# A change to a kernel

A Trainium2 kernel in Tile. Each change is traced through the code before it is run; then its result is given, and at the end why.

## The inputs

From the reference program:

~~~python
D_MODEL = 1024
BATCH = 1
SEQ = 256
DEPTH = 2
CTX_LEN = 256
GRID_W = 64
N_DIFF_HEADS = 4
DIFF_HEAD_DIM = 64
DIFF_V_DIM = 2 * DIFF_HEAD_DIM
DIFF_WIDTH = N_DIFF_HEADS * DIFF_V_DIM
ROPE_FREQS = DIFF_HEAD_DIM // 4
ROPE_THETA = 10000.0
Q_BLOCK = 128
POOL_WINDOWS = (2, 4, 8, 16)
N_POOL_GROUPS = len(POOL_WINDOWS)
POOL_GROUP_DIM = D_MODEL // 8
POOL_WIDTH = N_POOL_GROUPS * POOL_GROUP_DIM
MIX_WIDTH = DIFF_WIDTH + POOL_WIDTH
MIX_IN_WIDTH = 3 * DIFF_WIDTH + POOL_WIDTH
CONV_WIDTH = 31
CONV_CH = D_MODEL
D_FF = 2816
N_MOD = 9
N_EVEN = (DEPTH + 1) // 2
N_ODD = DEPTH // 2
ALPHA = (2.0 * DEPTH) ** 0.25
BETA = (8.0 * DEPTH) ** -0.25
FFN_HALF = 0.5
LN_EPS = 1e-5
kernel_name = 'hybrid_diffattn_pool_conformer_dit'
_first_inputs = setup_inputs
~~~

The reference program's inputs, by name, type and shape:

~~~text
x: float32 [1, 256, 1024]
c: float32 [1, 1024]
ctx: float32 [1, 256, 1024]
c_ctx: float32 [1024]
w_ada: float32 [2, 1024, 9216]
b_ada: float32 [2, 9216]
ln_g: float32 [2, 3, 1024]
ln_b: float32 [2, 3, 1024]
w_ffn_in: float32 [2, 2, 1024, 5632]
w_ffn_out: float32 [2, 2, 2816, 1024]
w_mix_in: float32 [1, 1024, 2048]
w_mix_out: float32 [1, 1024, 1024]
lam_q1: float32 [1, 64]
lam_k1: float32 [1, 64]
lam_q2: float32 [1, 64]
lam_k2: float32 [1, 64]
subln_g: float32 [1, 128]
w_pool: float32 [1, 4, 128, 128]
pool_scale: float32 [1, 512]
w_c1: float32 [1, 1024, 2048]
b_c1: float32 [1, 2048]
w_dw: float32 [1, 31, 1024]
b_dw: float32 [1, 1024]
conv_ln_g: float32 [1, 1024]
conv_ln_b: float32 [1, 1024]
w_c2: float32 [1, 1024, 1024]
b_c2: float32 [1, 1024]
~~~

## The kernel

This version passes the check below.

~~~python
import math
from contextlib import ExitStack
import concourse.bass as bass
import concourse.tile as tile
from concourse import mybir
from concourse.masks import make_identity
from concourse._compat import with_exitstack
F32 = mybir.dt.float32
F32R = mybir.dt.float32r
AF = mybir.ActivationFunctionType
ALU = mybir.AluOpType
AX = mybir.AxisListType
PSUM = bass.MemoryType.PSUM
P = 128
D = 1024
KT = D // P
SEQ = 256
DFF = 2816
NFF = DFF // P
NH = 4
DEPTH = 2
EPS = 1e-5
ALPHA = (2.0 * DEPTH) ** 0.25
TAPS = 31
HALO = TAPS // 2
WINS = (2, 4, 8, 16)
HOLD = 5
HP = 700
NSEL = 24
NADA = 3
DVE_CONV = 5
SHARE = 18
CO = {}
_n = 0
for _name, _w in (("c", 8), ("cc", 8), ("lng", 48), ("lnb", 48), ("cvg", 8), ("cvb", 8), ("bc1", 16), ("bdw", 8),
                  ("psc", 4), ("sub", 1), ("bad", 16)):
    CO[_name] = _n
    _n += _w
NCOL = _n
@with_exitstack
def body(ctx: ExitStack, tc: tile.TileContext, out, a):
    nc = tc.nc
    act, dve, pool, pe = nc.scalar, nc.vector, nc.gpsimd, nc.tensor
    const = ctx.enter_context(tc.tile_pool(name="const", bufs=1))
    rawp = ctx.enter_context(tc.tile_pool(name="rawp", bufs=3))
    wp = ctx.enter_context(tc.tile_pool(name="wp", bufs=6))
    tp = ctx.enter_context(tc.tile_pool(name="tp", bufs=2))
    colp = ctx.enter_context(tc.tile_pool(name="colp", bufs=1))
    rowp = ctx.enter_context(tc.tile_pool(name="rowp", bufs=1))
    mmp = ctx.enter_context(tc.tile_pool(name="mmp", bufs=5, space=PSUM))
    trp = ctx.enter_context(tc.tile_pool(name="trp", bufs=2, space=PSUM))
    adp = ctx.enter_context(tc.tile_pool(name="adp", bufs=1, space=PSUM))
    def mmt(name):
        return mmp.tile([P, 512], F32, tag="mm", name=name)
    def trt(name):
        return trp.tile([P, 512], F32, tag="tr", name=name)
    cols = const.tile([P, NCOL], F32, name="cols")
    nc.sync.dma_start(cols, a["cols"])
    ident = const.tile([P, P], F32, name="ident")
    make_identity(nc, ident)
    ones = const.tile([P, P], F32R, name="ones")
    dve.memset(ones.bitcast(F32), 1.0)
    SEL = const.tile([P, NSEL + P], F32R, name="SEL")
    dve.memset(SEL.bitcast(F32), 0.0)
    dve.memset(SEL.bitcast(F32)[:, NSEL:NSEL + 1], 1.0)
    mhalf = const.tile([P, 4], F32, name="mhalf")
    dve.memset(mhalf, -0.5)
    binit = const.tile([P, 512], F32, name="binit")
    pool.memset(binit, 0.0)
    def col(name, i=0, n=1):
        return cols[:, CO[name] + i: CO[name] + i + n]
    sc = const.tile([P, 16], F32, name="sc")
    act.activation(sc, col("c", 0, 16), AF.Silu)
    XH = const.tile([P, KT, 512], F32R, name="XH")
    XL = const.tile([P, KT, 512], F32R, name="XL")
    h = [const.tile([P, D], F32, name=f"h{t}") for t in range(2)]
    jobs = []
    loaded = []
    ready = []
    taken = [0]
    def w_add(src, widths):
        jobs.append((src, widths))
    def pump_load(n):
        while len(loaded) < min(n, len(jobs)):
            i = len(loaded)
            src, widths = jobs[i]
            tot = sum(widths)
            r = rawp.tile([P, 2048], F32, tag="raw", name=f"raw{i}")
            dst = r[:, :tot]
            if len(src.shape) == 3:
                dst = dst.rearrange("p (q f) -> p q f", q=src.shape[1])
            nc.sync.dma_start(dst, src)
            loaded.append(r)
    qmap = []
    alt = {}
    def spare(pool, q0, n, tag, **kw):
        for q in range(q0, q0 + n):
            alt[q] = lambda name: pool.tile([P, 1024], F32R, tag=tag or name[:2] + "x", name=name, **kw)
    def pump_split(n):
        while len(ready) < min(n, len(qmap)):
            q = len(ready)
            ji, off, w = qmap[q]
            pump_load(ji + 1)
            r = loaded[ji]
            wh, wl = (alt[q](f"{x}{q}") if q in alt else wp.tile([P, 1024], F32R, tag=x, name=f"{x}{q}") for x in ("wh", "wl"))
            act.copy(wh[:, :w], r[:, off:off + w])
            dve.tensor_tensor(wl[:, :w], r[:, off:off + w], wh[:, :w].bitcast(F32), ALU.subtract)
            ready.append((wh, wl))
    def wnext(ahead=5):
        q = taken[0]
        taken[0] += 1
        pump_load(qmap[q][0] + 3)
        pump_split(q + ahead)
        return ready[q]
    def add_ffn(l, i, T, parts):
        for ks in parts:
            for ff in range(ks[0], ks[1], 2):
                if T == 2 and ff == 0:
                    for hh in range(2):
                        w_add(a["wfl"][2 * l + i - 1, :, hh * 2048:(hh + 1) * 2048], (1024, 1024))
                elif T == 4:
                    for j in range(2):
                        w_add(a["wfi"][l, i, ff + j].rearrange("u p f -> p u f"), (1024, 1024))
                else:
                    for u in range(2):
                        w_add(a["wfi"][l, i, ff:ff + 2, u].rearrange("j p f -> p j f"), (1024, 1024))
            for n in range(2):
                for k0 in range(ks[0], ks[1], 4):
                    nk = min(4, ks[1] - k0)
                    w_add(a["wfo"][l, i, n, :, k0 * 512:(k0 + nk) * 512], (1024,) * (nk // 2))
    PARTS4 = ((0, 8), (8, 16), (16, 22))
    PARTS2 = ((0, 22),)
    add_ffn(0, 0, 4, PARTS4)
    for g in range(2):
        w_add(a["wu"][2 * g:2 * g + 2].rearrange("j p f -> p j f"), (1024, 1024))
    for hd in range(0, NH, 2):
        w_add(a["wqk"][0, hd:hd + 2].rearrange("j p f -> p j f"), (1024, 1024))
    w_add(a["wqk"][1, 0:2].rearrange("j p f -> p j f"), (1024, 1024))
    for hh in range(2):
        w_add(a["wv"][:, hh * 2048:(hh + 1) * 2048], (1024, 1024))
    w_add(a["wqk"][1, 2:4].rearrange("j p f -> p j f"), (1024, 1024))
    w_add(a["wpool"], (512,))
    for kk in (1, 0):
        for n in range(2):
            w_add(a["wmo"][n, :, kk * 2048:(kk + 1) * 2048], (1024, 1024))
    add_ffn(0, 1, 2, PARTS2)
    add_ffn(1, 0, 2, PARTS2)
    for hh in range(2):
        w_add(a["wcl"][:, hh * 2048:(hh + 1) * 2048], (1024, 1024))
    for j in range(2, 8):
        w_add(a["wc1"][j].rearrange("u p f -> p u f"), (1024, 1024))
    for n in range(2):
        for kk in range(2):
            w_add(a["wc2"][n, :, kk * 2048:(kk + 1) * 2048], (1024, 1024))
    add_ffn(1, 1, 2, PARTS2)
    for ji, (_, widths) in enumerate(jobs):
        off = 0
        for w in widths:
            qmap.append((ji, off, w))
            off += w
    def mm3(ps, lh, ll, rh, rl, first, last):
        pe.matmul(ps, lh, rh, start=first, stop=False)
        pe.matmul(ps, lh, rl, start=False, stop=False)
        pe.matmul(ps, ll, rh, start=False, stop=last)
    def split(dh, dl, src):
        act.copy(dh, src)
        dve.tensor_tensor(dl, src, dh.bitcast(F32), ALU.subtract)
    mcol = {}
    mrow = {}
    bg = []
    cur_ada = [None]
    vid, vrow = {}, {}
    def ada_jobs(l, v, streams, gate=None):
        if gate is None:
            for s in streams:
                vid[l, v, s] = len(vid)
        for ch in range(2):
            st = {}
            def load(q, ch=ch, st=st):
                adap = cur_ada[0]
                st["raw", q] = adap.tile([P, 1024], F32, tag="adaraw", name=f"ada{l}{v}{ch}{q}", bufs=NADA)
                nc.sync.dma_start(st["raw", q], a["wada"][l, v, ch, q // 2, :, (q % 2) * 1024:(q % 2 + 1) * 1024])
            def unit(q, ch=ch, st=st):
                if q == 0:
                    o = v * D + ch * 512
                    nc.sync.dma_start(binit[0:1, :], a["b_ada"][l:l + 1, o:o + 512])
                    for s in streams:
                        st[s] = cur_ada[0].tile([P, 512], F32, tag="acc", name=f"acc{l}{v}{ch}{s}")
                for s in streams:
                    for k in range(2):
                        kk = q * 2 + k
                        src = binit if kk == 0 else st[s]
                        dve.scalar_tensor_tensor(st[s], st["raw", q][:, k * 512:(k + 1) * 512],
                                                 sc[:, s * 8 + kk: s * 8 + kk + 1], src, ALU.mult, ALU.add)
            def parts(ch=ch, st=st):
                adap = cur_ada[0]
                for s in streams:
                    ah = adap.tile([P, 512], F32R, tag="ah", bufs=1, name=f"ah{l}{v}{ch}{s}")
                    al = adap.tile([P, 512], F32R, tag="al", bufs=1, name=f"al{l}{v}{ch}{s}")
                    act.copy(ah, st[s])
                    pool.tensor_tensor(al, st[s], ah.bitcast(F32), ALU.subtract)
                    st["hl", s] = ah, al
            def fin(ch=ch, st=st, parts=parts):
                parts()
                for s in streams:
                    ah, al = st["hl", s]
                    if gate is not None:
                        if ch == 0:
                            mrow[l, v, s] = (rowp if v == 5 else cur_ada[0]).tile([P, D], F32, tag=f"grow{s}", name=f"grow{l}{v}{s}", bufs=1)
                        ps = trt(f"adps{l}{v}{ch}{s}")
                        pe.matmul(ps, ones, ah, start=True, stop=False)
                        pe.matmul(ps, ones, al, start=False, stop=True)
                        act.mul(mrow[l, v, s][:, ch * 512:(ch + 1) * 512], ps, gate)
                    else:
                        if not vrow:
                            vrow["ps"] = adp.tile([P, 512], F32, tag="ad", name="vrows")
                        r = 2 * vid[l, v, s] + ch
                        sel = SEL[:, NSEL - r:NSEL - r + P]
                        pe.matmul(vrow["ps"], sel, ah, start=r == 0, stop=False)
                        pe.matmul(vrow["ps"], sel, al, start=False, stop=r == NSEL - 1)
            for q in range(4):
                bg.append((lambda load=load, q=q: load(q), lambda unit=unit, q=q: unit(q), len(streams)))
            bg.append((None, fin, 0))
    def vec_cols():
        assert 2 * len(vid) == NSEL
        rows = cur_ada[0].tile([NSEL, 512], F32, tag="acc", name="vrow_sb")
        act.copy(rows, vrow["ps"][0:NSEL, :])
        tr = trt("vrow_tr")[:, 0:4 * NSEL]
        for j in range(4):
            pe.transpose(tr[:, j * NSEL:(j + 1) * NSEL], rows[:, j * P:(j + 1) * P], ident[0:NSEL, 0:NSEL])
        mc = colp.tile([P, NSEL // 2, 2, 4], F32, name="mc")
        dve.tensor_copy(mc, tr.rearrange("p (j v c) -> p v c j", j=4, c=2))
        for key, i in vid.items():
            mcol[key] = mc[:, i].rearrange("p c j -> p (c j)")
    rate = [0.0, 0.0]
    def bg_one():
        for pre, _, _ in bg[:NADA]:
            if pre is not None and id(pre) not in done:
                done[id(pre)] = pre
                pre()
        bg.pop(0)[1]()
    done = {}
    def pace(n):
        rate[0], rate[1] = sum(w for _, _, w in bg) / n, 0.0
    def bgstep():
        rate[1] += rate[0]
        while bg and rate[1] >= bg[0][2]:
            rate[1] -= bg[0][2]
            bg_one()
    bst = {}
    def ln_part(key, i, n, src):
        if key not in bst:
            bst[key] = tp.tile([P, n, 6], F32, tag="bst", name=f"bst{key}")
        dve.bn_stats(bst[key][:, i, :], src)
    def ln_scale(key):
        mv = tp.tile([P, 2], F32, tag="mv", name=f"mv{key}")
        dve.bn_aggr(mv, bst[key])
        rs = tp.tile([P, 1], F32, tag="rs", name=f"rs{key}")
        pool.tensor_scalar(rs, mv[:, 1:2], EPS, None, ALU.add)
        last_pow[0] = pool.tensor_tensor(rs, rs, mhalf[:, 0:1], ALU.pow)
        return mv, rs
    def ln_norm(t, key):
        mv, rs = ln_scale(key)
        for n in range(2):
            sl = slice(n * 512, (n + 1) * 512)
            dve.tensor_scalar(h[t][:, sl], h[t][:, sl], mv[:, 0:1], rs, ALU.subtract, ALU.mult)
    xmp = [None, 1]
    def to_x(src_of, tok0, A, B, func, name):
        xm = xmp[0].tile([P, KT, P], F32, tag="xm", bufs=xmp[1], name="xm" + name)
        for half in range(2):
            tr = trt(f"tr{name}{half}")
            for j in range(4):
                k = half * 4 + j
                pe.transpose(tr[:, j * P:(j + 1) * P], src_of[:, k * P:(k + 1) * P], ident)
            for j in range(4):
                k = half * 4 + j
                if func == AF.Identity and j % 2 == 0:
                    dve.tensor_scalar(xm[:, k, :], tr[:, j * P:(j + 1) * P], A[:, k:k + 1], B[:, k:k + 1], ALU.mult, ALU.add)
                else:
                    act.activation(xm[:, k, :], tr[:, j * P:(j + 1) * P], func, bias=B[:, k:k + 1], scale=A[:, k:k + 1])
            sl = slice(half * 4, half * 4 + 4)
            split(XH[:, sl, tok0:tok0 + P], XL[:, sl, tok0:tok0 + P], xm[:, sl, :])
    def mod_cols(l, v, s, ln):
        li, i = ln
        sh, scl = mcol[l, v, s], mcol[l, v + 1, s]
        A = colp.tile([P, 8], F32, name=f"mA{l}{v}{s}")
        B = colp.tile([P, 8], F32, name=f"mB{l}{v}{s}")
        o = (li * 3 + i) * 8
        pool.tensor_scalar(B, scl, 1.0, None, ALU.add)
        pool.tensor_tensor(A, B, col("lng", o, 8), ALU.mult)
        pool.tensor_tensor(B, B, col("lnb", o, 8), ALU.mult)
        pool.tensor_tensor(B, B, sh, ALU.add)
        return A, B
    later = []
    last_pow = [None]
    def affine(t, l, i, eng):
        for j, key in enumerate(("ln_g", "ln_b")):
            row = rowp.tile([P, D], F32, tag="lnrow", name=f"{key}{l}{i}{t}")
            pool.dma_start(row, a[key][l, i].partition_broadcast(P))
            for n in range(2):
                sl = slice(n * 512, (n + 1) * 512)
                eng.tensor_tensor(h[t][:, sl], h[t][:, sl], row[:, sl], (ALU.mult, ALU.add)[j])
    def flush():
        with tc.issue_after(last_pow[0].ins):
            while later:
                later.pop(0)()
    def evac(ps, t, n, G, last, alpha, name, key=None):
        sl = slice(n * 512, (n + 1) * 512)
        tmp = tp.tile([P, 512], F32, tag="t2", bufs=3, name="ev" + name)
        dve.tensor_tensor(tmp, ps, G[:, sl], ALU.mult)
        if alpha != 1.0:
            dve.scalar_tensor_tensor(h[t][:, sl], h[t][:, sl], alpha, tmp, ALU.mult, ALU.add)
        else:
            (dve if last else pool).tensor_tensor(h[t][:, sl], h[t][:, sl], tmp, ALU.add)
        if key is not None:
            ln_part(key, n, 2, h[t][:, sl])
    def out_mm(ps, t, lh, ll, tok0, k, kk, w, first, last):
        wh, wl = w
        sl = slice(tok0 + t * P, tok0 + (t + 1) * P)
        ws = slice(kk * 512, (kk + 1) * 512)
        mm3(ps, lh[:, k, sl], ll[:, k, sl], wh[:, ws], wl[:, ws], first, last)
    def ffn(st, l, i, T, parts, gv, prep, finish, lead):
        nm = f"f{l}{i}"
        W = T * P
        gp = st.enter_context(tc.tile_pool(name="gp" + nm, bufs=1))
        xmp[:] = gp, 1
        nk = 8 if T == 4 else 16
        GH = gp.tile([P, nk, W], F32R, name="GH" + nm)
        GL = gp.tile([P, nk, W], F32R, name="GL" + nm)
        if T == 2 and (l, i) != (DEPTH - 1, 1):
            spare(gp, taken[0] + 66 - HOLD, 2, None, bufs=2)
        def gslice(q, n, sl):
            if q < nk:
                return GH[:, q:q + n, sl], GL[:, q:q + n, sl]
            sl = slice(SEQ + sl.start, SEQ + sl.stop)
            return XH[:, q - nk:q - nk + n, sl], XL[:, q - nk:q - nk + n, sl]
        def group(ps):
            wh, wl = wnext()
            for k in range(KT):
                mm3(ps, wh[:, k * P:(k + 1) * P], wl[:, k * P:(k + 1) * P], XH[:, k, 0:W], XL[:, k, 0:W],
                    k == 0, k == KT - 1)
            bgstep()
        def act_mul(gps, ups, g, n, name):
            sg = tp.tile([P, 512], F32, tag="t2", bufs=3, name="sg" + name)
            act.activation(sg, gps, AF.Silu)
            dve.tensor_tensor(sg, sg, ups, ALU.mult)
            split(*g, sg.rearrange("p (j w) -> p j w", j=n))
        for p0, p1 in parts:
            for ff in range(p0, p1, 2):
                q = ff - p0
                if T == 4:
                    for j in range(2):
                        gps, ups = mmt(f"g{nm}{ff}{j}"), mmt(f"u{nm}{ff}{j}")
                        group(gps)
                        group(ups)
                        act_mul(gps, ups, gslice(q + j, 1, slice(0, W)), 1, f"{nm}{ff}{j}")
                elif lead and ff == 0:
                    ws = [wnext() for _ in range(4)]
                    tr = None
                    for t in range(T):
                        ps = mmt(f"l{nm}{t}")
                        for k in range(KT):
                            out_mm(ps, t, XH, XL, 0, k, k % 2, ws[k // 2], k == 0, k == KT - 1)
                        sg = tp.tile([P, 512], F32, tag="t2", bufs=3, name=f"lsg{nm}{t}")
                        act.activation(sg[:, 0:256], ps[:, 0:256], AF.Silu)
                        dve.tensor_tensor(sg[:, 0:256], sg[:, 0:256], ps[:, 256:512], ALU.mult)
                        tr = trt(f"ltr{nm}{t}")
                        for j in range(2):
                            pe.transpose(tr[:, j * P:(j + 1) * P], sg[:, j * P:(j + 1) * P], ident)
                        ts = slice(t * P, (t + 1) * P)
                        split(GH[:, 0:2, ts], GL[:, 0:2, ts], tr[:, 0:256].rearrange("p (j t) -> p j t", j=2))
                    flush()
                else:
                    gps, ups = mmt(f"g{nm}{ff}"), mmt(f"u{nm}{ff}")
                    for ps in (gps, ups):
                        for j in range(2):
                            group(ps[:, j * W:(j + 1) * W])
                    act_mul(gps, ups, gslice(q, 2, slice(0, W)), 2, f"{nm}{ff}")
            final = p1 == NFF
            for n in range(2):
                if final and n == 1:
                    while bg:
                        bg_one()
                    prep()
                pss = [mmt(f"o{nm}{p0}{n}{t}") for t in range(T)]
                qs = list(range(p0, p1, 2))
                hold = []
                for qi, k0 in enumerate(qs):
                    hold.append((k0, wnext()))
                    bgstep()
                    if final and n == 1 and len(qs) - HOLD <= qi < len(qs) - 1:
                        continue
                    for t in range(T):
                        for kq, w in hold:
                            for kk in range(2):
                                gh, gl = gslice(kq + kk - p0, 1, slice(t * P, (t + 1) * P))
                                out_mm(pss[t], 0, gh, gl, 0, 0, kk, w, kq == p0 and kk == 0, kq == qs[-1] and kk == 1)
                        if qi == len(qs) - 1:
                            with tc.high_priority(HP if final else 0):
                                evac(pss[t], t, n, mrow[gv(t)], final and n == 1, ALPHA if p0 == 0 else 1.0,
                                     f"{nm}{p0}{n}{t}", f"{nm}{t}" if final else None)
                                if final and n == 1:
                                    finish(t)
                    hold = []
    with ExitStack() as st0:
        sp = st0.enter_context(tc.tile_pool(name="sp", bufs=1))
        xts = [sp.tile([P, KT, SEQ], F32, name=f"xt{s}") for s in range(2)]
        def load_x(ch):
            cs = slice(ch * 4, ch * 4 + 4)
            for s in range(2):
                nc.sync.dma_start(xts[s][:, cs, :], a["xT"][s].rearrange("p (k t) -> p k t", k=KT)[:, cs, :])
        c4 = sp.tile([P, 2, KT, 2], F32, name="c4")
        scv = sc.rearrange("p (s k) -> p s k", s=2)
        for ch in range(2):
            cs = slice(ch * 4, ch * 4 + 4)
            for v in range(2):
                ps = mmt(f"st{v}{ch}")
                for hh in range(2):
                    aw = sp.tile([P, 2048], F32, tag="aw", name=f"aw{v}{ch}{hh}", bufs=3)
                    nc.sync.dma_start(aw, a["wada"][0, v, ch, hh])
                    for kk in range(4):
                        k = hh * 4 + kk
                        pe.matmul(ps[0:2, :], scv[:, :, k], aw[:, kk * 512:(kk + 1) * 512], start=k == 0, stop=k == KT - 1)
                if v == 1:
                    load_x(ch)
                    if ch == 0:
                        pump_load(1)
                r2 = sp.tile([2, 512], F32, tag="r2", name=f"r2{v}{ch}", bufs=2)
                act.copy(r2, ps[0:2, :])
                tr = trt(f"sttr{v}{ch}")
                for j in range(4):
                    pe.transpose(tr[:, j * 2:(j + 1) * 2], r2[:, j * P:(j + 1) * P], ident[0:2, 0:2])
                dve.tensor_copy(c4[:, v, cs, :], tr[:, 0:8].rearrange("p (j s) -> p j s", s=2))
                for s in range(2):
                    m = c4[:, v, cs, s]
                    dve.tensor_tensor(m, m, col("bad", v * 8 + ch * 4, 4), ALU.add)
                    if v == 1:
                        dve.tensor_scalar(m, m, 1.0, None, ALU.add)
            for s in range(2):
                xt = xts[s]
                for k in range(ch * 4, ch * 4 + 4):
                    A, B = c4[:, 1, k, s:s + 1], c4[:, 0, k, s:s + 1]
                    if k % 2 == 0:
                        dve.tensor_scalar(xt[:, k, :], xt[:, k, :], A, B, ALU.mult, ALU.add)
                    else:
                        act.activation(xt[:, k, :], xt[:, k, :], AF.Identity, bias=B, scale=A)
                    if k % 2:
                        sl = slice(k - 1, k + 1)
                        split(XH[:, sl, s * SEQ:(s + 1) * SEQ], XL[:, sl, s * SEQ:(s + 1) * SEQ], xt[:, sl, :])
    AB = {}
    with ExitStack() as st1:
        hp = st1.enter_context(tc.tile_pool(name="hp", bufs=1))
        h += [hp.tile([P, D], F32, name=f"h{t}") for t in range(2, 4)]
        def load_rows(t):
            src = a["x"] if t < 2 else a["ctx"]
            nc.sync.dma_start(h[t], src[(t % 2) * P:(t % 2 + 1) * P, :])
        cur_ada[0] = st1.enter_context(tc.tile_pool(name="ada00", bufs=2))
        ada_jobs(0, 2, (0, 1), gate=0.5)
        for t in range(4):
            bg.append((None, lambda t=t: load_rows(t), 0))
        for v in (0, 1, 3, 4, 6, 7):
            ada_jobs(1, v, (0,))
        for v in (6, 7):
            ada_jobs(0, v, (0,))
        ada_jobs(0, 3, (0, 1))
        ada_jobs(0, 4, (0, 1))
        ada_jobs(0, 5, (0,), gate=1.0)
        def prep():
            vec_cols()
            AB[0, 1, 0] = mod_cols(0, 3, 0, (0, 0))
            AB[0, 1, 1] = mod_cols(0, 3, 1, (0, 0))
            AB[0, 2, 0] = mod_cols(0, 6, 0, (0, 1))
            AB[1, 0, 0] = mod_cols(1, 0, 0, (0, 2))
            AB[1, 1, 0] = mod_cols(1, 3, 0, (1, 0))
            AB[1, 2, 0] = mod_cols(1, 6, 0, (1, 1))
        def finish(t):
            ln_norm(t, f"f00{t}")
            A, B = AB[0, 1, t // 2]
            to_x(h[t], t * P, A, B, AF.Identity, f"a{t}")
            if t < 2:
                later.append(lambda: affine(t, 0, 0, pool))
        pace(62)
        ffn(st1, 0, 0, 4, PARTS4, lambda t: (0, 2, t // 2), prep, finish, False)
    h = h[:2]
    with ExitStack() as st2:
        mp = st2.enter_context(tc.tile_pool(name="mp", bufs=1))
        m2 = st2.enter_context(tc.tile_pool(name="m2", bufs=2))
        xmp[:] = m2, 2
        cosT = mp.tile([P, SEQ], F32, name="cosT")
        nc.sync.dma_start(cosT, a["cosT"])
        sinT = mp.tile([P, SEQ], F32, name="sinT")
        nc.sync.dma_start(sinT, a["sinT"])
        perm = mp.tile([P, P], F32, name="perm")
        nc.sync.dma_start(perm, a["perm"])
        INV = m2.tile([P, 4, SEQ], F32, tag="pt", bufs=4, name="INV")
        nc.sync.dma_start(INV, a["inv"].partition_broadcast(P))
        lq = m2.tile([P, 4, 64], F32, tag="rh", name="lq")
        nc.sync.dma_start(lq, a["lam"].partition_broadcast(P))
        lam = mp.tile([P, 4], F32, name="lam")
        dve.tensor_tensor(lq[:, 0:2, :], lq[:, 0:2, :], lq[:, 2:4, :], ALU.mult)
        dve.tensor_reduce(lam[:, 0:2], lq[:, 0:2, :], AX.X, ALU.add)
        act.activation(lam[:, 0:2], lam[:, 0:2], AF.Exp)
        dve.tensor_tensor(lam[:, 2:3], lam[:, 1:2], lam[:, 0:1], ALU.subtract)
        lam_init = 0.8 - 0.6 * math.exp(-0.3 * 0)
        dve.tensor_scalar(lam[:, 2:3], lam[:, 2:3], -lam_init, None, ALU.add)
        subg = mp.tile([P, 1], F32, name="subg")
        dve.tensor_scalar(subg, col("sub"), 1.0 - lam_init, None, ALU.mult)
        def proj(ps, tok0, tok1):
            wh, wl = wnext()
            for k in range(KT):
                mm3(ps, wh[:, k * P:(k + 1) * P], wl[:, k * P:(k + 1) * P], XH[:, k, tok0:tok1], XL[:, k, tok0:tok1],
                    k == 0, k == KT - 1)
        UP = m2.tile([P, 4, 272], F32, tag="pt", bufs=4, name="UP")
        SA = m2.tile([P, 4, 272], F32, tag="pt", bufs=4, name="SA")
        SB = m2.tile([P, 4, 272], F32, tag="pt", bufs=4, name="SB")
        pool.memset(UP, 0.0)
        for g in range(4):
            psu = mmt(f"u{g}")[:, 0:SEQ]
            proj(psu, 0, SEQ)
            act.copy(UP[:, g, 8:8 + SEQ], psu)
        pool.tensor_tensor(SA[:, :, 0:271], UP[:, :, 0:271], UP[:, :, 1:272], ALU.add)
        pool.tensor_tensor(SB[:, 1:4, 0:269], SA[:, 1:4, 0:269], SA[:, 1:4, 2:271], ALU.add)
        pool.tensor_tensor(SA[:, 2:4, 0:265], SB[:, 2:4, 0:265], SB[:, 2:4, 4:269], ALU.add)
        pool.tensor_tensor(SB[:, 3, 0:257], SA[:, 3, 0:257], SA[:, 3, 8:265], ALU.add)
        PH = mp.tile([P, 4, SEQ], F32R, name="PH")
        PL = mp.tile([P, 4, SEQ], F32R, name="PL")
        for g, win in enumerate(WINS):
            src = (SA, SB)[g % 2]
            o = 8 - win // 2
            pool.tensor_tensor(INV[:, g, :], src[:, g, o:o + SEQ], INV[:, g, :], ALU.mult)
            pool.tensor_tensor(INV[:, g, :], INV[:, g, :], UP[:, g, 8:8 + SEQ], ALU.subtract)
        pool.tensor_copy(PH, INV)
        pool.tensor_tensor(PL, INV, PH.bitcast(F32), ALU.subtract)
        def rope(ps, dh, dl, scale, name):
            rh = m2.tile([P, SEQ], F32, tag="rh", name="rh" + name)
            act.copy(rh, ps)
            rot = trt("rot" + name)[:, 0:SEQ]
            pe.matmul(rot, perm, rh, start=True, stop=True)
            t1 = m2.tile([P, SEQ], F32, tag="rt1", bufs=1, name="rt1" + name)
            dve.tensor_tensor(t1, rh, cosT, ALU.mult)
            t2 = m2.tile([P, SEQ], F32, tag="rt2", bufs=1, name="rt2" + name)
            dve.tensor_tensor(t2, rot, sinT, ALU.mult)
            dve.tensor_tensor(t1, t1, t2, ALU.add)
            act.activation(dh, t1, AF.Copy, scale=scale)
            if scale == 1.0:
                dve.tensor_tensor(dl, t1, dh.bitcast(F32), ALU.subtract)
            else:
                dve.scalar_tensor_tensor(dl, t1, scale, dh.bitcast(F32), ALU.mult, ALU.subtract)
        Q, K, PT, R1 = {}, {}, {}, {}
        def do_q(hd):
            Q[hd] = [mp.tile([P, SEQ], F32R, name=f"{g}{hd}") for g in ("qh", "ql")]
            psq = mmt(f"q{hd}")[:, 0:SEQ]
            proj(psq, 0, SEQ)
            rope(psq, *Q[hd], 0.125, f"q{hd}")
        def do_k(hd):
            KH, KL = K[hd] = [m2.tile([P, 512], F32R, tag=g, name=f"{g}{hd}") for g in ("kh", "kl")]
            psk = mmt(f"k{hd}")
            proj(psk, 0, 2 * SEQ)
            rope(psk[:, 0:SEQ], KH[:, 0:SEQ], KL[:, 0:SEQ], 1.0, f"k{hd}")
            split(KH[:, SEQ:], KL[:, SEQ:], psk[:, SEQ:])
        VH = mp.tile([P, 4, 512], F32R, name="VH")
        VL = mp.tile([P, 4, 512], F32R, name="VL")
        def do_v():
            pss = [mmt(f"v{t}") for t in range(4)]
            for q in range(4):
                w = wnext()
                for t in range(4):
                    for kk in range(2):
                        k = q * 2 + kk
                        out_mm(pss[t], t, XH, XL, 0, k, kk, w, k == 0, k == KT - 1)
            for t in range(4):
                split(VH[:, t, :], VL[:, t, :], pss[t])
        def attend(hd):
            (QH, QL), (KH, KL) = Q[hd], K[hd]
            pth, ptl = PT[hd] = [m2.tile([P, 4, SEQ], F32R, tag="pt", bufs=4, name=f"{g}{hd}") for g in ("pth", "ptl")]
            r1 = R1[hd] = mp.tile([P, 2], F32, name=f"r1{hd}")
            for qt in range(2):
                nm = f"{hd}{qt}"
                qs = slice(qt * P, (qt + 1) * P)
                e = m2.tile([P, 2, 512], F32, tag="xm", name="e" + nm)
                mx = m2.tile([P, 2], F32, tag="mx", name="mx" + nm)
                sm = m2.tile([P, 2], F32, tag="sm", name="sm" + nm)
                for m in range(2):
                    ps = mmt(f"s{nm}{m}")
                    ds = slice(m * 64, (m + 1) * 64)
                    mm3(ps, QH[ds, qs], QL[ds, qs], KH[ds, :], KL[ds, :], True, True)
                    dve.tensor_reduce(mx[:, m:m + 1], ps, AX.X, ALU.max, negate=True)
                    act.activation(e[:, m, :], ps, AF.Exp, bias=mx[:, m:m + 1], accum_out=sm[:, m:m + 1])
                c2 = m2.tile([P, 1], F32, tag="c2", name="c2" + nm)
                dve.reciprocal(c2, sm[:, 1:2])
                dve.reciprocal(r1[:, qt:qt + 1], sm[:, 0:1])
                dve.scalar_tensor_tensor(c2, c2, sm[:, 0:1], lam[:, 2:3], ALU.mult, ALU.mult)
                dve.scalar_tensor_tensor(e[:, 0, :], e[:, 1, :], c2, e[:, 0, :], ALU.mult, ALU.add)
                tr = trt("ptr" + nm)
                for kt in range(4):
                    pe.transpose(tr[:, kt * P:(kt + 1) * P], e[:, 0, kt * P:(kt + 1) * P], ident)
                split(pth[:, :, qs], ptl[:, :, qs], tr.rearrange("p (k q) -> p k q", k=4))
        def attend_out(hd):
            pth, ptl = PT[hd]
            r1 = R1[hd]
            po = mmt(f"po{hd}")[:, 0:SEQ]
            hs = slice(hd * P, (hd + 1) * P)
            for kt in range(4):
                mm3(po, VH[:, kt, hs], VL[:, kt, hs], pth[:, kt, :], ptl[:, kt, :], kt == 0, kt == 3)
            oT = m2.tile([P, SEQ], F32, tag="oT", bufs=1, name=f"oT{hd}")
            act.copy(oT, po)
            tr = trt(f"otr{hd}")[:, 0:SEQ]
            ss = m2.tile([P, 2], F32, tag="ss", name=f"ss{hd}")
            on = m2.tile([P, 2, P], F32, tag="on", bufs=1, name=f"on{hd}")
            for qt in range(2):
                qs = slice(qt * P, (qt + 1) * P)
                pe.transpose(tr[:, qs], oT[:, qs], ident)
            for qt in range(2):
                act.activation(on[:, qt, :], tr[:, qt * P:(qt + 1) * P], AF.Square, scale=r1[:, qt:qt + 1],
                               accum_out=ss[:, qt:qt + 1])
            pool.tensor_scalar(ss, ss, 1.0 / P, EPS, ALU.mult, ALU.add)
            pool.tensor_tensor(ss, ss, mhalf[:, 0:2], ALU.pow)
            for qt in range(2):
                dve.tensor_scalar(on[:, qt, :], tr[:, qt * P:(qt + 1) * P], ss[:, qt:qt + 1], r1[:, qt:qt + 1],
                                  ALU.mult, ALU.mult)
            tb = trt(f"otb{hd}")[:, 0:SEQ]
            for qt in range(2):
                pe.transpose(tb[:, qt * P:(qt + 1) * P], on[:, qt, :], ident)
            y = m2.tile([P, SEQ], F32, tag="y", name=f"y{hd}")
            act.activation(y, tb, AF.Copy, scale=subg)
            split(XH[:, hd, SEQ:2 * SEQ], XL[:, hd, SEQ:2 * SEQ], y)
        for hd in range(NH):
            do_q(hd)
        do_k(0)
        do_k(1)
        attend(0)
        do_v()
        attend(1)
        do_k(2)
        do_k(3)
        attend_out(0)
        attend(2)
        wh, wl = wnext()
        for g in range(4):
            pg = mmt(f"pg{g}")[:, 0:SEQ]
            gs = slice(g * P, (g + 1) * P)
            mm3(pg, wh[:, gs], wl[:, gs], PH[:, g, :], PL[:, g, :], True, True)
            y = m2.tile([P, SEQ], F32, tag="y", name=f"yp{g}")
            act.activation(y, pg, AF.Copy, scale=col("psc", g))
            split(XH[:, 4 + g, SEQ:2 * SEQ], XL[:, 4 + g, SEQ:2 * SEQ], y)
        attend_out(1)
        attend(3)
        attend_out(2)
        attend_out(3)
        flush()
        spare(m2, taken[0] + 4, 2, "pt", bufs=4)
        pss = {(n, t): mmt(f"mo{n}{t}") for n in range(2) for t in range(2)}
        for kk0 in (4, 0):
            ws = [wnext() for _ in range(4)]
            for t in range(2):
                for n in range(2):
                    for q in range(2):
                        for kk in range(2):
                            k = kk0 + q * 2 + kk
                            out_mm(pss[n, t], t, XH, XL, SEQ, k, kk, ws[2 * n + q], k == 4, k == 3)
                    if kk0 == 0:
                        with tc.high_priority(HP):
                            evac(pss[n, t], t, n, mrow[0, 5, 0], True, ALPHA, f"m{n}{t}", f"m0{t}")
                if kk0 == 0:
                    with tc.high_priority(HP):
                        ln_norm(t, f"m0{t}")
                        A, B = AB[0, 2, 0]
                        to_x(h[t], t * P, A, B, AF.Identity, f"b{t}")
                    later.append(lambda t=t: affine(t, 0, 1, pool))
    def sub_ffn(l, i, gates, ln, nxt):
        with ExitStack() as st:
            cur_ada[0] = st.enter_context(tc.tile_pool(name=f"ada{l}{i}", bufs=2))
            for (gl, gv, f) in gates:
                ada_jobs(gl, gv, (0,), gate=f)
            if nxt is None:
                lnr = [cur_ada[0].tile([P, D], F32, name=f"lnr{j}", bufs=1) for j in range(2)]
                for j, key in enumerate(("ln_g", "ln_b")):
                    nc.sync.dma_start(lnr[j], a[key][ln].partition_broadcast(P))
            def finish(t):
                if nxt is not None:
                    ln_norm(t, f"f{l}{i}{t}")
                    A, B = AB[nxt]
                    to_x(h[t], t * P, A, B, AF.Identity, f"{l}{i}{t}")
                    later.append(lambda: affine(t, *ln, pool))
                else:
                    mv, rs = ln_scale(f"f{l}{i}{t}")
                    for n in range(2):
                        sl = slice(n * 512, (n + 1) * 512)
                        dve.scalar_tensor_tensor(h[t][:, sl], h[t][:, sl], mv[:, 0:1], lnr[0][:, sl], ALU.subtract, ALU.mult)
                    for n in range(2):
                        sl = slice(n * 512, (n + 1) * 512)
                        dve.scalar_tensor_tensor(h[t][:, sl], h[t][:, sl], rs, lnr[1][:, sl], ALU.mult, ALU.add)
                        nc.sync.dma_start(out[0, t * P:(t + 1) * P, sl], h[t][:, sl])
            pace(56)
            ffn(st, l, i, 2, PARTS2, lambda t: (l, 2 if i == 0 else 8, 0), lambda: None, finish, True)
    sub_ffn(0, 1, [(0, 8, 0.5)], (0, 2), (1, 0, 0))
    sub_ffn(1, 0, [(1, 2, 0.5), (1, 5, 1.0)], (1, 0), (1, 1, 0))
    with ExitStack() as st3:
        cp = st3.enter_context(tc.tile_pool(name="cp", bufs=1))
        c2 = st3.enter_context(tc.tile_pool(name="c2", bufs=2))
        xmp[:] = c2, 2
        bcr = cp.tile([P, D], F32, name="bcr")
        nc.sync.dma_start(bcr, a["b_c2"][0].partition_broadcast(P))
        G = mrow[1, 5, 0]
        pool.tensor_tensor(bcr, bcr, G, ALU.mult)
        pool.tensor_scalar(bcr, bcr, 1.0 / ALPHA, None, ALU.mult)
        wd = cp.tile([P, 8 * TAPS], F32, name="wd")
        nc.sync.dma_start(wd, a["wdw"])
        warm = cp.tile([P, 1], F32, name="warm")
        zp = cp.tile([P, KT, SEQ + 2 * HALO], F32, name="zp")
        pool.memset(zp, 0.0)
        cv = cp.tile([P, KT, SEQ], F32, name="cv")
        taps = []
        sgi = [None]
        def glu(j, aps, gps, t0=0, n=SEQ):
            sg = tp.tile([P, 512], F32, tag="t2", bufs=3, name=f"csg{j}{t0}")
            sgi[0] = act.activation(sg[:, 0:n], gps, AF.Sigmoid, bias=col("bc1", 8 + j))
            dve.scalar_tensor_tensor(zp[:, j, HALO + t0:HALO + t0 + n], aps, col("bc1", j), sg[:, 0:n], ALU.add, ALU.mult)
        def dve_tap(j, tap):
            o = j * TAPS + tap
            if tap == 0:
                dve.tensor_scalar(cv[:, j, :], zp[:, j, 0:SEQ], wd[:, o:o + 1], col("bdw", j), ALU.mult, ALU.add)
            else:
                dve.scalar_tensor_tensor(cv[:, j, :], zp[:, j, tap:tap + SEQ], wd[:, o:o + 1], cv[:, j, :], ALU.mult, ALU.add)
        def tapstep(n):
            for _ in range(n):
                if taps:
                    dve_tap(*taps.pop(0))
        cvt = {}
        def back(j):
            half = j // 4
            for t in range(2):
                if (t, half) not in cvt:
                    cvt[t, half] = mmt(f"cvt{t}{half}")
                pe.transpose(cvt[t, half][:, (j % 4) * P:(j % 4 + 1) * P], cv[:, j, t * P:(t + 1) * P], ident)
                if j == 3:
                    ln_part(f"c{t}", 0, 5, cvt[t, 0])
                elif j > 3:
                    ln_part(f"c{t}", j - 3, 5, cvt[t, 1][:, (j % 4) * P:(j % 4 + 1) * P])
        ws = [wnext() for _ in range(4)]
        for t in range(2):
            ps = mmt(f"cl{t}")
            for k in range(KT):
                out_mm(ps, t, XH, XL, 0, k, k % 2, ws[k // 2], k == 0, k == KT - 1)
            ag = tp.tile([P, 512], F32, tag="t2", bufs=3, name=f"ag{t}")
            act.copy(ag, ps)
            tr = trt(f"cltr{t}")
            for j in range(4):
                pe.transpose(tr[:, j * P:(j + 1) * P], ag[:, j * P:(j + 1) * P], ident)
            for j in range(2):
                glu(j, tr[:, j * P:(j + 1) * P], tr[:, (2 + j) * P:(3 + j) * P], t * P, P)
        taps += [(j, tap) for j in range(2) for tap in range(TAPS)]
        for j in range(2, 8):
            ps = mmt(f"c1{j}")
            for u in range(2):
                wh, wl = wnext()
                for k in range(KT):
                    mm3(ps[:, u * SEQ:(u + 1) * SEQ], wh[:, k * P:(k + 1) * P], wl[:, k * P:(k + 1) * P],
                        XH[:, k, 0:SEQ], XL[:, k, 0:SEQ], k == 0, k == KT - 1)
                tapstep(4)
            glu(j, ps[:, 0:SEQ], ps[:, SEQ:])
            if j < DVE_CONV:
                taps += [(j, tap) for tap in range(SHARE if j == DVE_CONV - 1 else TAPS)]
        with tc.issue_after(sgi[0].ins):
            act.activation(warm, mhalf[:, 0:1], AF.Silu)
        flush()
        for t in range(2):
            later.append(lambda t=t: pool.tensor_tensor(h[t], h[t], bcr, ALU.add))
        flush()
        tapstep(len(taps))
        for j in range(3):
            back(j)
        pcs = {}
        for j in [DVE_CONV - 1] + list(range(DVE_CONV, 8)):
            pc = trt(f"pc{j}")[:, 0:SEQ]
            t0 = SHARE if j < DVE_CONV else 0
            for tap in range(t0, TAPS):
                dg = c2.tile([P, P], F32, tag="dg", name=f"dg{j}{tap}", bufs=8)
                o = j * TAPS + tap
                act.activation(dg, ident, AF.Copy, scale=wd[:, o:o + 1])
                pe.matmul(pc, dg, zp[:, j, tap:tap + SEQ], start=tap == t0, stop=tap == TAPS - 1)
            if j < DVE_CONV:
                part = c2.tile([P, SEQ], F32, name="part", bufs=1)
                act.copy(part, pc)
            else:
                act.activation(cv[:, j, :], pc, AF.Identity, bias=col("bdw", j))
                if j < 7:
                    back(j)
        back(3)
        back(7)
        dve.tensor_tensor(cv[:, DVE_CONV - 1, :], cv[:, DVE_CONV - 1, :], part, ALU.add)
        back(DVE_CONV - 1)
        rb = mmt("rb")
        for t in range(2):
            mv, rs = ln_scale(f"c{t}")
            mr = c2.tile([P, 1], F32, tag="mr", name=f"mr{t}")
            dve.tensor_scalar(mr, mv[:, 0:1], rs, -1.0, ALU.mult, ALU.mult)
            for i, v in enumerate((rs, mr)):
                dgr = c2.tile([P, P], F32, tag="dgr", name=f"dgr{t}{i}")
                dve.tensor_scalar(dgr, ident, v, None, ALU.mult)
                pe.matmul(rb[:, i * SEQ + t * P:i * SEQ + (t + 1) * P], ones.bitcast(F32), dgr, start=True, stop=True)
        for j in range(8):
            dve.tensor_tensor(cv[:, j, :], cv[:, j, :], rb[:, 0:SEQ], ALU.mult)
            dve.tensor_tensor(cv[:, j, :], cv[:, j, :], rb[:, SEQ:], ALU.add)
            act.activation(cv[:, j, :], cv[:, j, :], AF.Silu, bias=col("cvb", j), scale=col("cvg", j))
            if j % 2:
                sl = slice(j - 1, j + 1)
                split(XH[:, sl, SEQ:2 * SEQ], XL[:, sl, SEQ:2 * SEQ], cv[:, sl, :])
        spare(c2, taken[0] + 4, 4, None, bufs=4)
        for n in range(2):
            pss = [mmt(f"c2{n}{t}") for t in range(2)]
            ws = [wnext() for _ in range(4)]
            for t, k in [(t, 2 * q + kk) for q in range(4) for t in range(2) for kk in range(2)] if n == 0 else \
                    [(t, k) for t in range(2) for k in range(KT)]:
                out_mm(pss[t], t, XH, XL, SEQ, k, k % 2, ws[k // 2], k == 0, k == KT - 1)
                if k < KT - 1:
                    continue
                with tc.high_priority(HP):
                    evac(pss[t], t, n, G, True, ALPHA, f"c2{n}{t}", f"d{t}")
                    if n == 1:
                        ln_norm(t, f"d{t}")
                        A, B = AB[1, 2, 0]
                        to_x(h[t], t * P, A, B, AF.Identity, f"d{t}")
                if n == 1:
                    later.append(lambda t=t: affine(t, 1, 1, pool))
    sub_ffn(1, 1, [(1, 8, 0.5)], (1, 2), None)
def _layout(i):
    import numpy as np
    f = lambda v: np.asarray(v)
    ar = np.ascontiguousarray
    L = DEPTH
    o = {}
    def vec(v):
        return f(v).reshape(-1, P).T
    b_ada = f(i["b_ada"])
    o["cols"] = ar(np.concatenate([
        vec(i["c"]), vec(i["c_ctx"]), vec(i["ln_g"]), vec(i["ln_b"]), vec(i["conv_ln_g"]), vec(i["conv_ln_b"]),
        vec(i["b_c1"]), vec(i["b_dw"]), vec(i["pool_scale"]), vec(i["subln_g"]), vec(b_ada[0, :2 * D])], axis=1))
    o["wdw"] = ar(f(i["w_dw"])[0].reshape(TAPS, 8, P).transpose(2, 1, 0).reshape(P, 8 * TAPS))
    x, ctx = f(i["x"])[0], f(i["ctx"])[0]
    o["x"], o["ctx"] = ar(x), ar(ctx)
    o["xT"] = ar(np.stack([v.reshape(SEQ, KT, P).transpose(2, 1, 0).reshape(P, KT * SEQ) for v in (x, ctx)]))
    o["wada"] = ar(f(i["w_ada"]).reshape(L, 2, 4, P, 9, 2, 512).transpose(0, 4, 5, 1, 3, 2, 6).reshape(L, 9, 2, 2, P, 2048))
    o["b_ada"] = ar(b_ada)
    o["ln_g"], o["ln_b"] = ar(f(i["ln_g"])), ar(f(i["ln_b"]))
    o["wfi"] = ar(f(i["w_ffn_in"]).reshape(L, 2, KT, P, 2, NFF, P).transpose(0, 1, 5, 4, 3, 2, 6).reshape(L, 2, NFF, 2, P, 1024))
    wl = f(i["w_ffn_in"]).reshape(4, KT, P, 2, NFF, P)[1:, :, :, :, 0:2]
    o["wfl"] = ar(wl.transpose(0, 2, 1, 3, 4, 5).reshape(3, P, KT * 512))
    o["wfo"] = ar(f(i["w_ffn_out"]).reshape(L, 2, NFF, P, 2, 512).transpose(0, 1, 4, 3, 2, 5).reshape(L, 2, 2, P, NFF * 512))
    wm = f(i["w_mix_in"])[0]
    o["wv"] = ar(wm[:, 1024:1536].reshape(KT, P, 512).transpose(1, 0, 2).reshape(P, KT * 512))
    o["wqk"] = ar(wm[:, 0:1024].reshape(KT, P, 2, NH, P).transpose(2, 3, 1, 0, 4).reshape(2, NH, P, 1024))
    o["wu"] = ar(wm[:, 1536:].reshape(KT, P, 4, P).transpose(2, 1, 0, 3).reshape(4, P, 1024))
    o["wpool"] = ar(f(i["w_pool"])[0].transpose(1, 0, 2).reshape(P, 512))
    for nm, key in (("wmo", "w_mix_out"), ("wc2", "w_c2")):
        o[nm] = ar(f(i[key])[0].reshape(KT, P, 2, 512).transpose(2, 1, 0, 3).reshape(2, P, KT * 512))
    o["wcl"] = ar(f(i["w_c1"])[0].reshape(KT, P, 2, KT * P)[:, :, :, 0:2 * P].transpose(1, 0, 2, 3).reshape(P, KT * 512))
    c1 = f(i["w_c1"])[0].reshape(KT, P, 2, 8, P).transpose(3, 2, 1, 0, 4).reshape(8, 2, P, 1024)
    o["wc1"] = ar(c1)
    o["b_c2"] = ar(f(i["b_c2"]))
    o["lam"] = ar(np.stack([f(i["lam_" + k])[0] for k in ("q1", "q2", "k1", "k2")]))
    f4 = np.float32
    pos = np.arange(SEQ)
    inv = (f4(10000.0) ** (-np.arange(16, dtype=f4) / f4(16))).astype(f4)
    ang = np.stack([(pos // 64).astype(f4)[:, None] * inv, (pos % 64).astype(f4)[:, None] * inv], 1)
    tab = lambda v: ar(np.broadcast_to(v.astype(f4).transpose(1, 2, 0)[None, :, None], (2, 2, 2, 16, SEQ)).reshape(P, SEQ))
    o["cosT"], o["sinT"] = tab(np.cos(ang)), tab(np.sin(ang))
    perm = np.zeros((P, P), f4)
    for m in range(P):
        if m % 32 < 16:
            perm[m + 16, m] = -1.0
        else:
            perm[m - 16, m] = 1.0
    o["perm"] = perm
    cnt = np.stack([np.clip(pos - w // 2 + w, 0, SEQ) - np.clip(pos - w // 2, 0, SEQ) for w in WINS])
    o["inv"] = (1.0 / cnt).astype(f4)
    return o
def kernel(**inputs):
    import concourse.bacc as _bacc
    from concourse.bass_utils import run_bass_kernel_spmd as _run
    nc = _bacc.Bacc("TRN2", target_bir_lowering=False, num_devices=1)
    arrays, args = {}, {}
    for name, v in _layout(inputs).items():
        arrays[f"in_{name}"] = v
        args[name] = nc.dram_tensor(f"in_{name}", v.shape, mybir.dt.from_np(v.dtype), kind="ExternalInput").ap()
    out = nc.dram_tensor("out_0_dram", (1, SEQ, D), F32, kind="ExternalOutput").ap()
    with tile.TileContext(nc) as tc:
        body(tc, out, args)
    r = _run(nc, [arrays], core_ids=[0])
    return r.results[0]["out_0_dram"]
~~~

## The check

Each version is built for the chip and then run in the instruction-level simulator with its race detector on. The run must end, and the outputs must be finite and agree with the reference within bounds. A version can fail by a data race, a semaphore race, a deadlock, NaN or inf, wrong values, a read of memory that it has not written, or a refusal by the build. The simulator fills memory that was never written with NaN and refuses most reads of bytes that still belong to an earlier tile. Tile gives a tile its slot at its first write; tiles of one tag take their slots in the order in which the code first writes them, while other ready work may be reordered; a deadlock over slots is found when the kernel is built.

## Change 1, to the kernel above

~~~diff
--- before.py
+++ after.py
@@ -300,8 +300,8 @@
             for n in range(2):
                 sl = slice(n * 512, (n + 1) * 512)
                 eng.tensor_tensor(h[t][:, sl], h[t][:, sl], row[:, sl], (ALU.mult, ALU.add)[j])
-    def flush():
-        with tc.issue_after(last_pow[0].ins):
+    def flush(after=None):
+        with tc.issue_after((after or last_pow[0]).ins):
             while later:
                 later.pop(0)()
     def evac(ps, t, n, G, last, alpha, name, key=None):
@@ -418,13 +418,14 @@
                 for hh in range(2):
                     aw = sp.tile([P, 2048], F32, tag="aw", name=f"aw{v}{ch}{hh}", bufs=3)
                     nc.sync.dma_start(aw, a["wada"][0, v, ch, hh])
+                    if (ch, v, hh) == (1, 0, 1):
+                        load_x(0)
                     for kk in range(4):
                         k = hh * 4 + kk
                         pe.matmul(ps[0:2, :], scv[:, :, k], aw[:, kk * 512:(kk + 1) * 512], start=k == 0, stop=k == KT - 1)
-                if v == 1:
-                    load_x(ch)
-                    if ch == 0:
-                        pump_load(1)
+                if (ch, v) == (1, 1):
+                    pump_load(1)
+                    load_x(1)
                 r2 = sp.tile([2, 512], F32, tag="r2", name=f"r2{v}{ch}", bufs=2)
                 act.copy(r2, ps[0:2, :])
                 tr = trt(f"sttr{v}{ch}")
@@ -530,7 +531,7 @@
             pool.tensor_tensor(INV[:, g, :], src[:, g, o:o + SEQ], INV[:, g, :], ALU.mult)
             pool.tensor_tensor(INV[:, g, :], INV[:, g, :], UP[:, g, 8:8 + SEQ], ALU.subtract)
         pool.tensor_copy(PH, INV)
-        pool.tensor_tensor(PL, INV, PH.bitcast(F32), ALU.subtract)
+        pooled = pool.tensor_tensor(PL, INV, PH.bitcast(F32), ALU.subtract)
         def rope(ps, dh, dl, scale, name):
             rh = m2.tile([P, SEQ], F32, tag="rh", name="rh" + name)
             act.copy(rh, ps)
@@ -647,7 +648,7 @@
         attend(3)
         attend_out(2)
         attend_out(3)
-        flush()
+        flush(pooled)
         spare(m2, taken[0] + 4, 2, "pt", bufs=4)
         pss = {(n, t): mmt(f"mo{n}{t}") for n in range(2) for t in range(2)}
         for kk0 in (4, 0):
~~~

### Trace

1. The hunks, in order.
- `flush(after=None)`: the block is now `with tc.issue_after((after or last_pow[0]).ins)`. It touches no buffer, only the instruction the edge points to.
- Start-up loop: `load_x(0)` moves into the `hh` loop under `(ch, v, hh) == (1, 0, 1)`. `pump_load(1)` and `load_x(1)` move under `(ch, v) == (1, 1)`, in that order. It touches `xts[0]` and `xts[1]` (`[P, 8, 256]` F32, pool `sp`, bufs=1), the `aw` tag (bufs=3), `raw` (bufs=3) and the sync queue.
- `pooled = pool.tensor_tensor(PL, INV, ...)`: the returned instruction gets a name.
- `flush(pooled)` replaces `flush()` before the mix-out projection.

2. `flush` without an argument: does it behave as before? `after` is None, so `after or last_pow[0]` gives `last_pow[0]`. The calls in `ffn` and in the convolution section pass nothing. `last_pow[0]` is set by `last_pow[0] = pool.tensor_tensor(rs, rs, mhalf[:, 0:1], ALU.pow)`, first reached in `finish` of the first FFN, ahead of every flush. These calls are unchanged.

3. `flush(pooled)`: is the object usable? `pooled` is the return of `pool.tensor_tensor`, the same builder whose return already serves `last_pow[0].ins`. The assignment stands in the `st2` block at the same level as `flush(pooled)`, and is traced before it, so the name exists. Its truth value under `or` would matter only if such an object could be false; if it were, `last_pow[0]` would be chosen, which is also a valid instruction.

4. What order does `flush(pooled)` remove or add? The queued lambdas are `affine(t, 0, 0, pool)` for t = 0, 1. Each issues `pool.dma_start(row, ...)` and `pool.tensor_tensor(h[t]...)`. The old edge went to the pow of `ln_scale("f003")`, the last one in the first FFN; the new edge goes to the subtract into `PL`, later on the same Pool engine. Could it close a cycle? `PL` depends on `INV`, `UP`, the `wu` projections and `XH`. `XH` comes from `to_x(h[t], ...)`, which reads `h[t]` before affine overwrites it. Nothing upstream of `PL` needs the affine result. The next reader of `h[t]` is `evac(pss[n, t], ...)`, traced after the flush, and Tile's tracked RAW dependency holds it. `lnrow` has bufs=1, and its rotations are DMA, two reads, next DMA, all traced in that order. No cycle and no lost data dependency.

5. The start-up loop, old form, by hand. Trip ch=0: v=0 takes aw tiles (0,0,0) and (0,0,1); v=1 takes (1,0,0) and (1,0,1), then `load_x(0)` writes `xts[s][:, 0:4, :]` for both s. After the v loop the modulation block runs, still inside `for ch`: `for s in range(2): xt = xts[s]; for k in range(ch * 4, ch * 4 + 4)`. With ch=0, k runs 0, 1, 2, 3, reading exactly what `load_x(0)` wrote.

6. The new form, trip ch=0. v=0, hh=0: `(0, 0, 0) == (1, 0, 1)` is false. v=0, hh=1: `(0, 0, 1)` is false. v=1, hh=0: `(0, 1, 0)` is false. v=1, hh=1: `(0, 1, 1)` is false. After each hh loop, `(0, 0) == (1, 1)` and `(0, 1) == (1, 1)` are false. So no `load_x` call is traced during ch=0.

7. Who writes `xts[0][:, 0, :]` before its first read? The block after the v loop sits at the indentation of `for v in range(2)`, thus inside `for ch`, and no hunk moves it. At ch=0, s=0, k=0 it issues `dve.tensor_scalar(xt[:, k, :], xt[:, k, :], A, B, ALU.mult, ALU.add)`. The input is the 256 columns of `xts[0][:, 0, :]`. The tile was made by `sp.tile([P, KT, SEQ], ...)`, with no memset or copy. The only DMA into it is in `load_x`, which has not been called. At k=1, `act.activation(xt[:, k, :], xt[:, k, :], AF.Identity, bias=B, scale=A)` reads `xts[0][:, 1, :]` likewise. The same holds for k=2, 3 and for s=1.

8. Could scheduling put the later load first? Tile derives dependencies from the traced order. The read at ch=0 is traced before the DMA of `load_x(0)` at ch=1, so the pair is write-after-read: the DMA waits for the in-place work and the `split`, instead of the work waiting for the DMA. The late load cannot rescue the read on any schedule.

9. What bytes are read? `sp` is the first pool entered after the long-lived ones, and no earlier tile has been released in the code above. Its bytes are thus fresh memory, never written, which the simulator fills with NaN. The `split` at k=1 would carry that into `XH[:, 0:2, 0:256]` and `XL`, and from there into every gate and up matmul of the first FFN. NaN downstream is therefore a consequence; the cause met first is the unwritten read.

10. The trip ch=1, for completeness. `load_x(0)` at (1,0,1) writes chunk 0 of both tiles with raw x; nothing reads chunk 0 again, since k runs 4 to 7. At v=1, `pump_load(1)` loads `raw0`, and then `load_x(1)` writes chunk 1 before the ch=1 modulation block reads it. That half is correct.

11. Slots and queue. `aw` sees 8 tiles over 3 slots; each reuse waits for fp32 matmuls on an earlier tile, and those need only `sc` and earlier aw loads. The sync queue now holds `load_x(0)` behind aw (0,1,1) in traced order; it waits for ch=0 splits, which need c4 of ch=0, available from the first four aw tiles. `raw0` is the first of 3 raw slots. No deadlock arises here, and no space grows.

12. Weighing. The `flush(pooled)` change is sound: its edge points to an earlier Pool instruction and data dependencies stay tracked. The load move is faulty on every schedule: the ch=0 block reads `xts[s][:, 0:4, :]` with no traced write before it. The first such access is the `dve.tensor_scalar` at s=0, k=0, and the expected failure is a read of never-written memory; reporting it as NaN on the way is the nearest alternative.

Verdict before the run: it reads memory that it has not written, or goes out of bounds (chance of passing: 2 in 100).

### Result

The version read memory that it had not written, or went out of bounds.

~~~text
RuntimeError: Attempt to read data for sbuf tensor xt0_107 (id: 17) accessed memory that's uninitialized
~~~

## Trying a fix

Step 7 found this fault: `xt0_107` is the tile named `xt0`, `xts[0]`, read uninitialized at ch=0 before `load_x(0)`. A repair must trace modulation after both loads; a second `ch` loop does so and keeps the later load, which an earlier `load_x(0)` would undo.

~~~diff
--- before.py
+++ after.py
@@ -438,4 +438,5 @@
                     if v == 1:
                         dve.tensor_scalar(m, m, 1.0, None, ALU.add)
+        for ch in range(2):
             for s in range(2):
                 xt = xts[s]
~~~

The first loop now fills all of `c4` and traces `load_x(0)` and `load_x(1)`; only then does the second loop read chunks 0 and 1, so every read follows a traced write. `c4` and `xts` have bufs=1 and hold both chunks, so no space grows, and no `aw` load waits on modulation. The remaining risk is a fault in `flush(pooled)` that the early stop hid; step 4 found no cycle there, so passing is likely. Chance of passing: 91 in 100.

The patched version passed the check.

The run confirms that both chunks of `xts` are now written before modulation reads them, and that `flush(pooled)` passes in this combination, though no run tested that hunk alone; the patched version was not run on a chip. It cures the fault. The try asks too much where it says that a repair must trace modulation after both loads: chunk 0 needs only `load_x(0)` and the `c4` values of trip 0 before it, so modulating it in trip 1 right after `v` = 0 would also serve.

## Why change 1 failed

The deciding rule, that never-written memory may as a rule not be read, comes from the check and the message; the traced order of a read and a later write is what keeps the late DMA from helping. Before the change, `load_x(ch)` under `if v == 1` ran in every trip of `for ch`, ahead of that trip's modulation block.

A chip would be harmed (not run): leftover SBUF bytes would be scaled and split into `XH` and `XL` for k = 0 to 3 in both streams, and the real x of that chunk would arrive after the chunk's last use.

The trace in hindsight. Steps 6 and 7 decided it: all four trips of `ch` = 0 were evaluated against the guards, then the unmoved block was shown to read a tile with no writer. Step 8 rightly ruled out the late load by the traced order. The recount holds: 8 `aw` tiles over 3 slots, `c4` of trip 0 from the first four. The result settles whether the checker reports the read or a later NaN: it stops at the read. Step 12's choice of k = 0 is not confirmed, since the message gives the tensor but no instruction. The failing run did not reach a verdict on `flush(pooled)`; the patched version keeps that line and passes.

To carry over. When a load is moved to a later trip of an unrolled loop, evaluate its guard for every trip and check that each reader that needs the loaded bytes is traced after it, including readers in the same loop body that the change left in place.
